# A change to a kernel

A Trainium2 kernel in raw Bass. Each change is traced through the code before it is run; then its result is given, and at the end why.

## The inputs

From the reference program:

~~~python
D_MODEL = 1024
BATCH = 1
SEQ = 256
DEPTH = 2
GRID_W = 64
CTX_LEN = 256
HEAD_DIM = 64
ATTN_SCALE = HEAD_DIM ** -0.5
BLOCK = 128
N_MIX_HEADS = D_MODEL // HEAD_DIM
A_HEADS = N_MIX_HEADS // 2
A_KV_HEADS = A_HEADS // 4
A_WINDOW = 128
B_HEADS = N_MIX_HEADS - A_HEADS
NA_KH_MAX = 8
NA_KW = 16
NA_QCOLS = 16
NA_KCOLS = 32
C_HEADS = D_MODEL // (2 * HEAD_DIM)
C_VDIM = 2 * HEAD_DIM
ROPE_THETA = 10000.0
ROPE_AXIS_DIM = HEAD_DIM // 2
FF_DIM = 256 * math.ceil(8 * D_MODEL / (3 * 256))
N_EXPERTS = 8
TOP_K = 2
EXPERT_FF = 7 * D_MODEL // 2
LN_EPS = 1e-5
N_EVEN = (DEPTH + 1) // 2
N_ODD = DEPTH // 2
DN_ALPHA = (2 * DEPTH) ** 0.25
DN_BETA = (8 * DEPTH) ** -0.25
MASK_VALUE = -1e30
A_Q = A_HEADS * HEAD_DIM
A_KV = A_KV_HEADS * HEAD_DIM
B_W = B_HEADS * HEAD_DIM
AB_SPLITS = [A_Q, A_Q + A_KV, A_Q + 2 * A_KV, A_Q + 2 * A_KV + B_W, A_Q + 2 * A_KV + 2 * B_W]
AB_IN = A_Q + 2 * A_KV + 3 * B_W
AB_OUT = A_Q + B_W
C_QK = C_HEADS * 2 * HEAD_DIM
~~~

The reference program's inputs, by name, type and shape:

~~~text
x: float32 [1, 256, 1024]
c: float32 [1, 1024]
ctx: float32 [1, 256, 1024]
c_ctx: float32 [1024]
w_mod: float32 [2, 1024, 6144]
b_mod: float32 [2, 6144]
ln_g: float32 [2, 2, 1024]
ln_b: float32 [2, 2, 1024]
w_in_ab: float32 [1, 1024, 2304]
w_out_ab: float32 [1, 1024, 1024]
sink_a: float32 [1, 8]
rpb_b: float32 [1, 8, 15, 31]
w_in_c: float32 [1, 1024, 3072]
w_out_c: float32 [1, 1024, 1024]
lam_c: float32 [1, 4, 64]
subln_c: float32 [1, 128]
w_ffn_up: float32 [1, 1024, 5632]
w_ffn_down: float32 [1, 2816, 1024]
w_router: float32 [1, 1024, 8]
w_exp_up: float32 [1, 8, 1024, 7168]
w_exp_down: float32 [1, 8, 3584, 1024]
~~~

## The kernel

This version passes the check below. Parts that the changes do not touch are left out, as marked.

~~~python
import math
from contextlib import ExitStack
import numpy as np
import concourse.bass as bass
from concourse import mybir
F32 = mybir.dt.float32
F32R = mybir.dt.float32r
U32 = mybir.dt.uint32
I32 = mybir.dt.int32
ALU = mybir.AluOpType
ACT = mybir.ActivationFunctionType
AX = mybir.AxisListType
P = 128
D = 1024
KT = D // P
SEQ = 256
CTX = 256
BLK = 4
# ... lines 19 to 21 left out
GRID_W = 64
ROWS = SEQ // GRID_W
# ... lines 24 to 33 left out
NE = 8
EFF = 3584
EFT = EFF // P
# ... lines 37 to 41 left out
CW = 2048
# ... lines 43 to 45 left out
LANE = 32
# ... lines 47 to 50 left out
ZL = 2 * GRID_W - 1
C_ID, C_ROT, C_MA, C_MB, C_COS, C_SIN, C_IOTA, C_ADD = 0, 128, 256, 768, 832, 1088, 1344, 1352
C_ALL = 1354
NS = 3
BIG = 2 * P
# ... lines 56 to 95 left out
def item_constants():
# ... lines 97 to 101 left out
    cm[:, M_SUM:M_SUM + LANE] = np.tile(np.eye(LANE, dtype=np.float32), (P // LANE, 1))
# ... lines 103 to 116 left out
def trunk(nc, x, ctx_in, vecs, consts, item_consts, w_mod, ln_g, ln_b, w_in_ab, w_out_ab, sink_a, rpb, w_in_c,
          w_out_c, lam_c, subln, w_up, w_down, w_router, w_eup, w_edown, out):
    ctx = ExitStack()
    with ctx:
        base = 16512
        def sb(name, shape, dt, off):
            return nc.alloc_sbuf_tensor_at(name, shape, dt, offset=base + off)
        def sem(name):
            return ctx.enter_context(nc.semaphore(name))
        K = 1024
        X = sb("X", [P, BLK, D], F32, 0)
# ... lines 128 to 133 left out
        CN = sb("CN", [P, C_ALL], F32, 112 * K)
# ... lines 135 to 137 left out
        VT = sb("VT", [P, 160], F32, o); o += 640
# ... lines 139 to 156 left out
        S = sb("S", [P, 2, 4, 512], F32, R0 + 58 * K)
# ... lines 158 to 168 left out
        T = sb("T", [P, 2, 512], F32, R0 + 60 * K)
        GATE = sb("GATE", [P, 2, D], F32, R0 + 64 * K)
        LNR = sb("LNR", [P, 2, D], F32, R0 + 72 * K)
        TMP = sb("TMP", [P, 512], F32, R0 + 80 * K)
# ... lines 173 to 183 stand in the diff
        CPI = len(order)
        BPI = 6 * NST
        SPI = CPI - BPI
        big_at = [q for q, o in enumerate(order) if o[0] == "big"]
        small_at = [q for q, o in enumerate(order) if o[0] != "big"]
        assert CPI % MRING == 0 and len(big_at) == BPI
        FS = sb("FS", [P, KT, NS * LANE], F32, 0)
        SEL = sb("SEL", [P, 2, 640], F32, 3 * K)
        GA = sb("GA", [P, EFT, BIG], F32, 16 * K)
        HE = sb("HE", [P, KT, BIG], F32R, 44 * K)
        LE = sb("LE", [P, KT, BIG], F32R, 52 * K)
        FE = sb("FE", [P, KT, BIG], F32, 52 * K)
        TH = sb("TH", [P, 2, 4, BIG], F32R, 44 * K)
        BH = sb("BH", [P, 2, CW], F32R, 60 * K)
        RAWA = sb("RAWA", [P, 4, CW], F32, 76 * K)
        RAWAL = sb("RAWAL", [P, 4, CW], F32R, 76 * K)
# ... lines 200 to 202 left out
        BACKR = sb("BACKR", [P, 5, 2 * P], F32R, 112 * K + 512)
# ... lines 204 to 206 left out
        RAWB = sb("RAWB", [P, MRING - 4, CW], F32, R0)
        RAWBL = sb("RAWBL", [P, MRING - 4, CW], F32R, R0)
        LNR3 = sb("LNR3", [P, 2, D], F32, 92 * K)
        GS = sb("GS", [P, NS, EFT, LANE], F32, R0 + 40 * K)
# ... lines 211 to 224 stand in the diff
        YS = sb("YS", [P, NS, 512], F32, o)
        YSH = sb("YSH", [P, NS, 512], F32R, o); o += 6144
        assert o <= R0 + 82624, o - R0
        o = 112 * K + 512 + 5 * 2 * P * 4
        ACC = [sb(f"ACC{i}", [P, 512], F32, at) for i, at in enumerate((108 * K, 110 * K, R0 + 82624, o))]
# ... lines 230 to 261 left out
        PS = ctx.enter_context(nc.psum_tensor("PS", [P, 8, 512], F32))
        fbias = nc.dram_tensor("bias_rows", [B_HEADS * DR, GRID_W, ZL], F32, kind="Internal").ap()
        ident = CN[:, C_ID:C_ID + P]
# ... lines 265 to 283 left out
        for st in range(FT // 2):
# ... lines 285 to 305 left out
        for part in (("mod", 0), ("mod", 1), ("mod", 2), ("weight", 0), ("mod", 3), ("weight", 1),
                     ("mod", 4), ("mod", 5), ("mod", 6), ("mod", 7)):
# ... lines 308 to 328 left out
        def kview(kind, t):
            k = {"s": 8, "m": 4, "h": 2}[kind]
            return t[:, 0:CW // 2 if kind == "h" else CW].rearrange("p (k n) -> p k n", k=k)
# ... lines 332 to 407 left out
        s_fev = sem("gathered_modulated_by_vector")
# ... lines 409 to 427 left out
        s_gev = sem("gathered_modulated")
        s_heh = sem("gathered_hi_ready")
        s_he = sem("gathered_split")
        s_bhi = sem("big_weights_hi_ready")
        s_blo = sem("big_weights_lo_ready")
        s_bused = sem("big_chunk_used")
        s_sused = sem("small_chunk_used")
        s_bsil = sem("big_silu_done")
        s_bmul = sem("big_product_ready")
        s_btp = sem("big_product_transposed")
        s_bga = sem("big_product_copied")
        s_th = sem("big_product_hi_ready")
# ... lines 440 to 446 stand in the diff
        s_gtp = sem("return_matrix_in_psum")
        s_gtc = sem("return_matrix_ready")
        s_sc2 = sem("scattered_in_psum")
        s_myd = sem("expert_out_added")
# ... lines 451 to 454 left out
        s_ylo = sem("weighted_out_lo_ready")
# ... lines 456 to 571 left out
        def expert_raw(q):
            slot = q % MRING
            return RAWA[:, slot, :] if slot < 4 else RAWB[:, slot - 4, :]
        def expert_low(q):
            slot = q % MRING
            return RAWAL[:, slot, :] if slot < 4 else RAWBL[:, slot - 4, :]
        def expert_landed(q, i):
            return s_mland[q % MRING], i * (16 * CPI // MRING) + 16 * (q // MRING + 1)
        def chunk_used(q, i):
# ... lines 581 to 583 left out
                ahead = 1
            if q in big_at:
                return s_bused, i * BPI + ((ahead - 1) * BPI + big_at.index(q) + 1)
# ... lines 587 to 594 stand in the diff
            eng.wait_ge(s_tab, 1)
            return eng.value_load(TAB[0:1, 0:1], min_val=1, max_val=NE - 1)
        @block.sync
        def _(sp):
# ... lines 599 to 601 left out
            def load_tokens(half):
                cols = slice(half * 512, (half + 1) * 512)
                for b in range(2):
                    sp.dma_start(X[:, b, cols], ctx_in[0, b * P:(b + 1) * P, cols]).then_inc(s_x[half], 16)
                    sp.dma_start(X[:, 2 + b, cols], x[0, b * P:(b + 1) * P, cols]).then_inc(s_x[half], 16)
# ... lines 607 to 611 left out
            for what, c in loads:
# ... lines 613 to 617 left out
                else:
                    kind, src = chunks[c]
                    sp.dma_start(kview(kind, raw(what, c)), src).then_inc(landed(what, c)[0], 16)
                if (what, c) == ("weight", 1):
# ... lines 622 to 624 left out
            def load_experts(i, phase):
                e = {}
                for q, (who, what, st, h) in enumerate(order):
                    if (what == "d") != (phase == "down"):
                        continue
                    if who not in e:
                        n = 3 if who == "big" else who
                        e[who] = sp.value_load(TAB[0:1, bass.ds(i + (TE + n * NI), 1)], min_val=0, max_val=NE - 1)
                    if q >= MRING or not isinstance(i, int):
                        sp.wait_ge(*chunk_used(q - MRING, i))
# ... lines 635 to 641 stand in the diff
            with sp.Fori(0, last_i) as i:
                load_experts(i, "down")
                load_experts(i + 1, "up")
# ... lines 645 to 648 left out
            for n, (b, half) in enumerate(((2, 0), (2, 1), (3, 0), (3, 1))):
                cols = slice(half * 512, (half + 1) * 512)
                sp.wait_ge(s_fin, n + 1)
                sp.dma_start(out[0, (b - 2) * P:(b - 1) * P, cols], X[:, b, cols]).then_inc(s_out, 16)
            sp.wait_ge(s_out, 64)
        @block.gpsimd
        def _(gp):
            gp.memset(ZP[:, :], 0.0).then_inc(s_zp, 1)
            gp.memset(ZERO[:, :], 0.0).then_inc(s_zero, 1)
            gp.memset(ST[:, :, 2:LANE], 0.0).then_inc(s_stz, 1)
# ... lines 659 to 671 left out
            for r in range(ROWS):
                for kr in range(ROWS):
                    src = fb[kr - r + ROWS - 1][:, GRID_W - 1:GRID_W - 1 + GRID_W * (ZL - 1)]
                    src = src.rearrange("h (c y) -> c h y", y=ZL - 1)[:, :, 0:GRID_W]
# ... lines 676 to 678 left out
            for p in range(3):
# ... lines 680 to 685 left out
                if p == 2:
# ... lines 687 to 689 left out
                    gp.dma_start(WR[:, :, 0:NE], w_router[0].rearrange("(k p) e -> p k e", p=P)).then_inc(s_wr, 16)
# ... lines 691 to 702 left out
        def _(pe):
            mm = nc.tensor.matmul
            def mm3(ps, ah, al, bh, bl, start, stop):
                mm(ps, ah, bh, start=start, stop=False)
                mm(ps, ah, bl, start=False, stop=False)
                return mm(ps, al, bh, start=False, stop=stop)
# ... lines 709 to 711 left out
            def mod_columns(n, bank):
                pe.wait_ge(s_modrow, n + 1)
                for j in range(4):
                    at = (mod_block(n) * 4 + j) * 2
# ... lines 716 to 787 left out
            def h_halves():
                for n, b in enumerate(ln_blocks(0)):
# ... lines 790 to 795 left out
                    for dt in range(KT):
                        bank, at = half_place(1, turn, dt)
# ... lines 798 to 801 left out
            def turn_latents(n):
# ... lines 803 to 807 left out
                for dt in range(KT):
                    bank, at = half_place(2, 0, dt)
# ... lines 810 to 813 left out
            def turn_context(part):
# ... lines 815 to 819 left out
                for dt in range(4 * part, 4 * part + 4):
                    bank, at = half_place(2, 1, dt)
# ... lines 822 to 930 left out
            def attention0():
                gs = groups[0]
                pe.wait_ge(s_qdr, NT0)
                pe.wait_ge(s_rope, N_ROPE0)
                def scores(gi, b, g, units):
                    nk = n_keys(0, b)
                    for j in units:
# ... lines 938 to 940 left out
                        qt, half, kt = head_of(0, g, j)
# ... lines 942 to 987 left out
            def attention1():
                pe.wait_ge(s_qdr, NT0 + NT1)
                pe.wait_ge(s_rope, N_ROPE)
                def scores(i):
                    gi, (b, g) = NG0 + i, groups[1][i]
                    for j in range(4):
                        if i >= 1:
                            pe.wait_ge(s_exp, 4 * (gi - 1) + j + 1)
                        qt, half, kt = head_of(1, g, j)
# ... lines 997 to 1135 left out
            def router():
# ... lines 1137 to 1163 left out
                mm(PS[:, 2, 8:16], one, MASKS[:, 0, :], start=False, stop=True).then_inc(s_rk, 1)
                pe.wait_ge(s_pr, 1)
                mm(PS[0:NC, 3, 16:24], one[0:NC, 0:NC], CMPR, start=True, stop=True).then_inc(s_nd, 1)
                pe.wait_ge(s_pp, 1)
                mm(PS[0:NC, 3, 24:25], tri[0:NC, 0:NC], PRES, start=True, stop=True).then_inc(s_ix, 1)
# ... lines 1169 to 1171 left out
                mm(PS[0:1, 3, 72:72 + n], CM[0:NC, M_E:M_E + 1], CHOICE, start=True, stop=True).then_inc(s_tb, 1)
# ... lines 1173 to 1184 left out
            def gather(i, dt):
                if dt >= 2:
                    pe.wait_ge(s_gev, i * KT + (dt - 1))
# ... lines 1188 to 1191 left out
            def scatter_split(bank, b, n, start, last_half=False):
                hi = YAH[:, n, :] if n < 2 else YSH[:, n - 2, :]
                lo = YLB[:, n, :] if last_half else YLO[:, n, :] if n < 4 else YLX[:, :]
                at = BACKR[:, n, b * P:(b + 1) * P]
# ... lines 1196 to 1201 left out
            def scatter_last(sources):
                for bank, b in ((7, 0), (1, 1)):
                    for n in sources:
                        if n == 1 + NS:
                            mm(PS[:, bank, :], BACKR[:, n, b * P:(b + 1) * P].bitcast(F32), YS[:, n - 2, :], start=False,
# ... lines 1207 to 1210 left out
            def experts():
# ... lines 1212 to 1215 left out
                for dt in range(KT):
                    gather_small(dt)
                pe.wait_ge(s_selb, 1)
                for dt in range(KT):
# ... lines 1220 to 1286 stand in the diff
                        last.then_inc(s_gtp, 1)
                    def big_down(nh, st):
                        n = nh * NST + st
                        a = 4 * NST + n
                        pe.wait_ge(s_tl, i * (2 * NST) + (n + 1))
                        if n == 0:
                            pe.wait_ge(s_bsil, i * (2 * NST) + 2 * NST)
                        pe.wait_ge(s_blo, i * BPI + (BPI + a + 1))
                        wh, wl = kview("m", BH[:, a % 2, :]), kview("m", expert_low(big_at[a]))
                        for k in range(4):
                            for s in range(2):
                                sl = slice(s * P, (s + 1) * P)
                                last = mm3(PS[:, 2 * nh + s, :], TH[:, n % 2, k, sl], TL[:, n % 2, k, sl],
                                           wh[:, k, :], wl[:, k, :], st == 0 and k == 0, st == NST - 1 and k == 3)
                        last.then_inc(s_bused, 1)
# ... lines 1302 to 1310 stand in the diff
                            pe.wait_ge(s_ylo, i * 10 + (1, 2, 5)[j])
                        pe.wait_ge(*expert_landed(q, i))
                        w = kview("m", expert_raw(q))
                        for k in range(4):
                            last = mm(PS[k * LANE:(k + 1) * LANE, 4 + j, :], GS[:, j, st * 4 + k, :], w[:, k, :],
                                      start=(st == 0), stop=(st == NST - 1))
                        last.then_inc(s_sused, 1)
                    def up():
                        if first:
                            pe.wait_ge(s_gfs, 2)
# ... lines 1321 to 1372 stand in the diff
                                big_turn(NST - 1, 1)
                            small_down(0, st, 2, more)
                        for st in range(NST):
# ... lines 1376 to 1378 left out
                            if st == 1:
                                pe.wait_ge(s_back01, i + 1)
                                pe.wait_ge(s_ylo, i * 10 + 5)
# ... lines 1382 to 1384 left out
                        for st in range(NST):
                            small_down(1, st, 2, more)
                            if more and st < 4:
                                if st == 0:
                                    pe.wait_ge(s_sel, i + 2)
                                    pe.wait_ge(s_selb, i + 2)
                                    pe.wait_ge(s_myd, i * 4 + 2)
                                gather(i + 1, 2 * st)
                                gather(i + 1, 2 * st + 1)
                            if not more and st == 3:
                                pe.wait_ge(s_myd, i * 4 + 1)
                                pe.wait_ge(s_ylo, i * 10 + 7)
                                scatter_last((0, 1))
                            if not more and st == 5:
                                pe.wait_ge(s_ylo, i * 10 + 9)
                                scatter_last((2, 3))
                        if not more:
                            pe.wait_ge(s_ylo, i * 10 + 10)
# ... lines 1403 to 1422 left out
        def _(act):
# ... lines 1424 to 1498 left out
            def attention0():
                gs = groups[0]
# ... lines 1501 to 1535 left out
            def attention1():
# ... lines 1537 to 1547 left out
                def squares(i):
                    q, g = i // 4, i % 4
                    act.wait_ge(s_osb, i + 1)
                    for h in range(2):
                        at = 2 * g + h
# ... lines 1553 to 1582 left out
            def gates(p):
                n = (0, 4, 8, 10)[p]
                for s in ((0, 1) if p < 2 else (1,)):
                    for half in range(2):
                        act.wait_ge(s_gps, n + 1)
                        dst = GATE3 if p == 3 else GATE[:, s, :]
# ... lines 1589 to 1600 left out
            def modulate(h, turn, dts):
                l, seg = h // 2, 3 * (h % 2)
                half, toks = half_tokens(h, turn)
                for dt in dts:
                    act.wait_ge(s_hps, h_before[h] + turn * KT + min(dt // 2 * 2 + 2, KT))
                    bank, at = half_place(h, turn, dt)
# ... lines 1607 to 1686 left out
            fn(LSUM[:, :], PS[:, 4, 0:SEQ], ACT.Copy).then_inc(s_ll, 1)
# ... lines 1688 to 1691 left out
            def gathered(i, dt):
# ... lines 1693 to 1696 left out
                fn(FS[:, dt, :], ps[:, BIG:SLOTS], ACT.Identity, bias=shift, scale=scale).then_inc(s_gev, 1)
            def gathered_hi(i, kh):
                act.wait_ge(s_gev, i * KT + 4 * (kh + 1))
                half = slice(4 * kh, 4 * kh + 4)
                fn(HE[:, half, :], FE[:, half, :], ACT.Copy).then_inc(s_heh, 1)
            def out_hi(j, nh, i):
                if nh == 0:
                    act.wait_ge(s_back01, i + 1)
                if j == "big":
                    act.wait_ge(s_bused, i * BPI + (4 * NST + (nh + 1) * NST))
# ... lines 1707 to 1709 left out
                else:
                    act.wait_ge(*small_used(j, "d", NST - 1, nh, i))
# ... lines 1712 to 1723 left out
            act.wait_ge(*expert_landed(big_at[0], 0))
            fn(BH[:, 0, :], expert_raw(big_at[0]), ACT.Copy).then_inc(s_bhi, 1)
            for kh in range(2):
                for dt in (4 * kh, 4 * kh + 1):
                    act.wait_ge(s_gat, 4 * kh + 2)
                    fn(FE[:, dt, :], PS[:, dt // 2, dt % 2 * BIG:(dt % 2 + 1) * BIG], ACT.Identity,
                       bias=MODC[:, 1, 24 + dt, 0:1], scale=MODC[:, 1, 32 + dt, 0:1]).then_inc(s_gev, 2)
                act.wait_ge(s_fev, 2 * kh + 2)
                gathered_hi(0, kh)
            last_i = last_load(act)
            def phases(i):
                def big_hi(a):
                    act.wait_ge(*expert_landed(big_at[a], i))
                    if a >= 2 or not isinstance(i, int):
# ... lines 1738 to 1744 stand in the diff
                        fn(MT[:, s, :], PS[:, s, :], ACT.Silu).then_inc(s_bsil, 1)
                def big_copy(st, s):
                    act.wait_ge(s_btp, i * (2 * NST) + (2 * st + s + 1))
                    fn(GA[:, 4 * st:4 * st + 4, s * P:(s + 1) * P],
                       PS[:, big_turn_bank(st, s), :].rearrange("p (k q) -> p k q", k=4), ACT.Copy).then_inc(s_bga, 1)
                def big_product_hi(n):
                    st = n % NST
                    act.wait_ge(s_bused, i * BPI + (4 * NST + max(n - 1, 0)))
# ... lines 1753 to 1767 stand in the diff
                    fn(BACK[:, 2 * part:2 * part + n, :],
# ... lines 1769 to 1797 stand in the diff
                        for st in range(NST):
                            n = nh * NST + st
                            if (nh, st) == (1, 0):
                                for j in (0, 1, "big", 2):
                                    out_hi(j, 0, i)
# ... lines 1803 to 1808 stand in the diff
                                big_product_hi(n + 1)
                    if not more:
                        for n in range(4):
# ... lines 1812 to 1817 left out
                    out_hi("big", 1, i)
# ... lines 1819 to 1834 left out
        def _(dve):
# ... lines 1836 to 1854 left out
            for l in range(DEPTH):
                for seg in (1, 4):
                    at = VT[:, l * 48 + seg * 8:l * 48 + seg * 8 + 8]
# ... lines 1858 to 1940 left out
            def attention0():
                gs = groups[0]
                n_sink = [0]
                dve.wait_ge(s_zero, 1)
                def front(gi, b, g):
                    nk = n_keys(0, b)
                    two = b >= 2
                    for j in range(4):
# ... lines 1949 to 1953 left out
                        if two:
                            add = CN[:, C_MA + (b - 2) * SEQ:C_MA + (b - 1) * SEQ] if g < 2 else \
# ... lines 1956 to 2016 left out
            def attention1():
# ... lines 2018 to 2053 left out
                def block_lo(q):
                    b = 2 + q
                    for half in range(2):
                        dve.wait_ge(s_oth, NG0 + 2 * q + half + 1)
                        dst = slice(half * 4, half * 4 + 4)
# ... lines 2059 to 2340 left out
            def last_sums(i):
# ... lines 2342 to 2352 left out
                v.scalar_tensor_tensor(YS[:, NS - 1, :], PS[:, 3 + NS, :], SLOTW(1 + NS), gate, ALU.mult, ALU.mult)\
                    .then_inc(s_ylo, 1)
                for n in range(2):
# ... lines 2356 to 2360 left out
                    v.tensor_scalar(SV[:, n:n + 1], MV[:, n, 1:2], EPS, None, ALU.add).then_inc(s_var, 1)
                dve.wait_ge(s_lnr3, 32)
                for n in range(2):
# ... lines 2364 to 2367 left out
                    for h in range(2):
                        cols = slice(h * 512, (h + 1) * 512)
                        v.scalar_tensor_tensor(X[:, 2 + n, cols], X[:, 2 + n, cols], RS[:, n:n + 1], LNR3[:, 1, cols],
                                               ALU.mult, ALU.add).then_inc(s_fin, 1)
# ... lines 2372 to 2379 left out
            def gathered_odd(kh):
                for dt in (4 * kh + 2, 4 * kh + 3):
                    dve.wait_ge(s_gat, 4 * kh + 4)
                    v.tensor_scalar(FE[:, dt, :], PS[:, dt // 2, dt % 2 * BIG:(dt % 2 + 1) * BIG],
                                    MODC[:, 1, 32 + dt, 0:1], MODC[:, 1, 24 + dt, 0:1], ALU.mult, ALU.add)\
                        .then_inc(s_fev, 1)
# ... lines 2386 to 2394 left out
            def phases(i):
                first = isinstance(i, int)
                def big_lo(a):
                    dve.wait_ge(s_bhi, i * BPI + (a + 1))
                    v.tensor_tensor(expert_low(big_at[a]), expert_raw(big_at[a]), BH[:, a % 2, :].bitcast(F32),
                                    ALU.subtract).then_inc(s_blo, 1)
                def big_product(st):
                    dve.wait_ge(s_bused, i * BPI + (4 * st + 4))
                    for s in range(2):
                        dve.wait_ge(s_bsil, i * (2 * NST) + (2 * st + s + 1))
                        if st >= 1:
                            dve.wait_ge(s_btp, i * (2 * NST) + (2 * (st - 1) + s + 1))
                        v.tensor_tensor(AF[:, s, :], MT[:, s, :], PS[:, 2 + s, :], ALU.mult).then_inc(s_bmul, 1)
# ... lines 2408 to 2454 stand in the diff
                    for nh in range(2):
                        for st in range(NST):
                            n = nh * NST + st
# ... lines 2458 to 2460 left out
                            if n + 1 < 2 * NST:
                                big_lo(4 * NST + n + 1)
# ... lines 2463 to 2490 left out
INPUTS = ["x", "ctx", "vecs", "consts", "item_consts", "w_mod", "ln_g", "ln_b", "w_in_ab", "w_out_ab", "sink_a", "rpb_b",
          "w_in_c", "w_out_c", "lam_c", "subln_c", "w_ffn_up", "w_ffn_down", "w_router", "w_exp_up", "w_exp_down"]
def in_chunks(w, axes):
    w = w.transpose(axes)
    return np.ascontiguousarray(w).reshape(*w.shape[:-2], CW)
def kernel(**inputs):
    import concourse.bacc as bacc
    from concourse.bass_utils import run_bass_kernel_spmd
    given = {k: np.ascontiguousarray(v) for k, v in inputs.items()}
    given["vecs"] = np.concatenate([given["b_mod"].reshape(-1, P), given["c"].reshape(-1, P),
                                    given["c_ctx"].reshape(-1, P)]
# ... lines 2502 to 2508 stand in the diff
    nc = bacc.Bacc("TRN2", target_bir_lowering=False, num_devices=1)
    arrays, args = {}, []
    for name in INPUTS:
        a = given[name]
# ... lines 2513 to 2517 left out
~~~

## The check

Each version is built for the chip and then run in the instruction-level simulator with its race detector on. The run must end, and the outputs must be finite and agree with the reference within bounds. A version can fail by a data race, a semaphore race, a deadlock, NaN or inf, wrong values, a read of memory that it has not written, or a refusal by the build. The simulator fills memory that was never written with NaN and refuses most reads of bytes that still belong to an earlier tile.

## Change 1, to the kernel above

~~~diff
--- before.py
+++ after.py
@@ -173,11 +173,10 @@
         WR = sb("WR", [P, KT, LANE], F32, 113 * K)
         LSUM = sb("LSUM", [P, SEQ], F32, R0 + 48 * K)
         NST = EFT // 4
-        up_order = [(0, "g", 0), (0, "g", 1), (1, "g", 0), ("big", "g", 0),
-                    (1, "g", 1), (2, "g", 0), (2, "g", 1), ("big", "g", 1),
-                    (0, "u", 0), (0, "u", 1), (1, "u", 0), ("big", "u", 0),
-                    (1, "u", 1), (2, "u", 0), (2, "u", 1), ("big", "u", 1)]
-        order = [(who, what, st, kh) for st in range(NST) for who, what, kh in up_order]
+        up_order = [(0, 0), (0, 1), ("big", 0), (0, 2), (0, 3), (1, 0), ("big", 1), (1, 1),
+                    (1, 2), (1, 3), ("big", 2), (2, 0), (2, 1), (2, 2), ("big", 3), (2, 3)]
+        UPI = NS * NST
+        order = [(who, "u", st, kq) for st in range(NST) for who, kq in up_order]
         order += [(who, "d", st, 0) for st in range(NST) for who in (0, 1, "big", 2)]
         order += [(who, "d", st, 1) for st in range(NST) for who in (0, "big", 1)]
         order += [(2, "d", st, 1) for st in range(NST)]
@@ -211,14 +210,14 @@
         o = R0 + 40 * K + 4 * NS * EFT * LANE
         MT = sb("MT", [P, 2, 512], F32, o); o += 4096
         AF = sb("AF", [P, 2, 512], F32, o); o += 4096
-        TL = sb("TL", [P, 2, 4, BIG], F32R, o - 8192)
+        TL = sb("TL", [P, 2, 4, BIG], F32R, 52 * K)
         SSIL = sb("SSIL", [P, NS, P], F32, o); o += 4 * NS * P
         assert o <= R0 + 60 * K
         CM = sb("CM", [P, CM_ALL], F32, R0 + 60 * K)
         o = R0 + 60 * K + 4 * CM_ALL + (-4 * CM_ALL) % 32
         SR = sb("SR", [P, 368], F32, o); o += 4 * 368
         TAB = sb("TAB", [1, 96], I32, o); o += 4 * 96
-        SST = sb("SST", [P, 3, 512], F32, o)
+        SST = sb("SST", [P, 3, 256], F32, o)
         YLX = sb("YLX", [P, 512], F32R, o); o += 6144
         YA = sb("YA", [P, 2, 512], F32, o)
         YAH = sb("YAH", [P, 2, 512], F32R, o); o += 4096
@@ -440,7 +439,6 @@
         s_tl = sem("big_product_split")
         s_sev = sem("small_sums_copied")
         s_stp = sem("small_sums_transposed")
-        s_sadd = sem("small_lanes_added")
         s_ssil = sem("small_silu_done")
         s_smul = sem("small_product_ready")
         s_y = sem("expert_out_copied")
@@ -587,8 +585,8 @@
             return s_sused, i * SPI + (ahead * SPI + small_at.index(q) + 1)
         def big_turn_bank(st, s):
             return 7 if (st, s) == (NST - 1, 1) else 6
-        def turn_bank(n):
-            return 7 - n % 2
+        def sum_bank(n):
+            return 5 - n % 2
         def small_used(who, what, st, h, i):
             return s_sused, i * SPI + (SPI + small_at.index(order.index((who, what, st, h))) + 1)
         def last_load(eng):
@@ -635,7 +633,7 @@
                     if what == "d":
                         src = w_edown[bass.ds(e[who], 1), h, st]
                     else:
-                        src = w_eup[bass.ds(e[who], 1), int(what == "u"), st, h]
+                        src = w_eup[bass.ds(e[who], 1), st, h]
                     sp.dma_start(expert_raw(q), src.rearrange("e p n -> p (e n)")).then_inc(s_mland[q % MRING], 16)
             load_experts(0, "up")
             last_i = last_load(sp)
@@ -1220,67 +1218,70 @@
                     gather_big(dt)
                 def phases(i):
                     first = isinstance(i, int)
-                    def big_up(st, what, kh):
-                        a = 4 * st + 2 * (what == "u") + kh
-                        if st == 0 and what == "g":
-                            pe.wait_ge(s_he, i * 2 + (kh + 1))
-                        if st >= 1 and kh == 0:
-                            pe.wait_ge(s_bsil if what == "g" else s_bmul, i * (2 * NST) + 2 * st)
+                    def big_up(st, kq):
+                        a = 4 * st + kq
+                        if st == 0 and kq % 2 == 0:
+                            pe.wait_ge(s_he, i * 2 + (kq // 2 + 1))
                         pe.wait_ge(s_blo, i * BPI + (BPI + a + 1))
-                        wh, wl = kview("m", BH[:, a % 2, :]), kview("m", expert_low(big_at[a]))
-                        for k in range(4):
-                            kt = kh * 4 + k
-                            for s in range(2):
-                                sl = slice(s * P, (s + 1) * P)
-                                last = mm3(PS[:, 2 * (what == "u") + s, :], HE[:, kt, sl], LE[:, kt, sl],
-                                           wh[:, k, :], wl[:, k, :], kt == 0, kt == KT - 1)
+                        wh = BH[:, a % 2, :].rearrange("p (k g n) -> p k g n", k=2, g=2)
+                        wl = expert_low(big_at[a]).rearrange("p (k g n) -> p k g n", k=2, g=2)
+                        for g in range(2):
+                            if kq == 0 and st >= 1:
+                                pe.wait_ge(s_bmul if g else s_bsil, i * (2 * NST) + 2 * st)
+                            if kq == 0 and st == 0 and g and not first:
+                                pe.wait_ge(s_ylo, i * 10 - 1)
+                            for k in range(2):
+                                kt = kq * 2 + k
+                                for s in range(2):
+                                    sl = slice(s * P, (s + 1) * P)
+                                    last = mm3(PS[:, 2 * g + s, :], HE[:, kt, sl], LE[:, kt, sl],
+                                               wh[:, k, g, :], wl[:, k, g, :], kt == 0, kt == KT - 1)
                         last.then_inc(s_bused, 1)
-                    def small_up(st, j, what, kh):
-                        n = 6 * st + 3 * (what == "u") + j
-                        q = order.index((j, what, st, kh))
-                        if kh == 0:
+                    def small_up(st, j, kq):
+                        n = NS * st + j
+                        q = order.index((j, "u", st, kq))
+                        if kq == 0:
                             if n >= 2:
-                                pe.wait_ge(s_sev, i * (6 * NST) + (n - 1))
+                                pe.wait_ge(s_sev, i * UPI + (n - 1))
                             elif not first:
-                                pe.wait_ge(s_ylo, i * 10 + (j - 4))
+                                pe.wait_ge(s_ylo, i * 10 - 3)
                         pe.wait_ge(*expert_landed(q, i))
-                        w = kview("m", expert_raw(q))
-                        for k in range(4):
-                            last = mm(PS[k * LANE:(k + 1) * LANE, 4 + n % 2, :],
-                                      FS[:, kh * 4 + k, j * LANE:(j + 1) * LANE], w[:, k, :],
-                                      start=(kh == 0), stop=(kh == 1))
+                        w = expert_raw(q).rearrange("p (k a n) -> p k a n", k=2, a=4)
+                        for k in range(2):
+                            kt = 2 * kq + k
+                            for a in range(4):
+                                last = mm(PS[a * LANE:(a + 1) * LANE, sum_bank(n), 0:256],
+                                          FS[:, kt, j * LANE:(j + 1) * LANE], w[:, k, a, :],
+                                          start=(kt == 0), stop=(kt == KT - 1))
                         last.then_inc(s_sused, 1)
                     def small_turn(n):
-                        pe.wait_ge(s_sev, i * (6 * NST) + (n + 1))
-                        if n >= 2:
-                            pe.wait_ge(s_sadd, i * (6 * NST) + (n - 1))
-                        if n % 2 == 1:
-                            if n == 7:
-                                pe.wait_ge(s_bga, i * (2 * NST) + 2)
-                            elif n in (9, 11, 15):
-                                pe.wait_ge(s_gtc, i * 3 + {9: 1, 11: 2, 15: 3}[n])
-                            elif n > 7 and n % 6 == 1:
-                                pe.wait_ge(s_bga, i * (2 * NST) + n // 6 * 2)
-                            elif n in (1, 3) and not first:
-                                pe.wait_ge(s_myd, i * 4 + (-1 if n == 1 else 0))
-                        for ht in range(4):
-                            last = nc.tensor.transpose(PS[:, turn_bank(n), ht * P:(ht + 1) * P],
-                                                       SST[:, n % 3, ht * P:(ht + 1) * P], ident)
+                        pe.wait_ge(s_sev, i * UPI + (n + 1))
+                        if n >= 1:
+                            pe.wait_ge(s_smul, i * UPI + n)
+                        for h in range(2):
+                            last = nc.tensor.transpose(PS[:, 7, h * P:(h + 1) * P],
+                                                       SST[:, n % 3, h * P:(h + 1) * P], ident)
                         last.then_inc(s_stp, 1)
                     def big_turn(st, s):
                         n = 2 * st + s
                         pe.wait_ge(s_bmul, i * (2 * NST) + (n + 1))
-                        if s == 0:
-                            pe.wait_ge(s_sadd, i * (6 * NST) + 6 * (st + 1))
-                        elif st < NST - 1:
+                        if (st, s) == (NST - 1, 1):
+                            pe.wait_ge(s_smul, i * UPI + UPI)
+                        elif n >= 1:
                             pe.wait_ge(s_bga, i * (2 * NST) + n)
+                        elif not first:
+                            pe.wait_ge(s_myd, i * 4)
+                        if s == 0 and st in (1, 2):
+                            pe.wait_ge(s_gtc, i * 3 + (st + 1))
                         for k in range(4):
                             last = nc.tensor.transpose(PS[:, big_turn_bank(st, s), k * P:(k + 1) * P], AF[:, s, k * P:(k + 1) * P], ident)
                         last.then_inc(s_btp, 1)
                     def back_turn(part):
                         if part == 0:
                             pe.wait_ge(s_selg, i + 1)
-                        pe.wait_ge(s_sadd, i * (6 * NST) + (8, 10, 14)[part])
+                        pe.wait_ge(s_bga, i * (2 * NST) + (2, 2, 4)[part])
+                        if part >= 1:
+                            pe.wait_ge(s_gtc, i * 3 + part)
                         for m in range(4 * part, min(4 * part + 4, 10)):
                             last = nc.tensor.transpose(PS[:, 6, m % 4 * P:(m % 4 + 1) * P],
                                                        SEL[:, m % 2, m // 2 * P:(m // 2 + 1) * P], ident)
@@ -1302,9 +1303,9 @@
                     def small_down(nh, st, j, more):
                         q = order.index((j, "d", st, nh))
                         if nh == 0:
-                            pe.wait_ge(s_smul, i * (3 * NST) + (3 * st + j + 1))
+                            pe.wait_ge(s_smul, i * UPI + (NS * st + j + 1))
                             if st == 0 and j < 2:
-                                pe.wait_ge(s_sev, i * (6 * NST) + (6 * NST - 1 + j))
+                                pe.wait_ge(s_sev, i * UPI + (UPI - 1 + j))
                             if st == 0 and j == 2:
                                 pe.wait_ge(s_bga, i * (2 * NST) + 2 * NST - 1)
                         elif st == 0:
@@ -1321,52 +1322,49 @@
                         else:
                             pe.wait_ge(s_gev, i * KT + KT)
                         for st in range(NST):
-                            n = 6 * st
-                            small_up(st, 0, "g", 0)
-                            small_up(st, 0, "g", 1)
+                            n = NS * st
+                            small_up(st, 0, 0)
+                            small_up(st, 0, 1)
                             if st >= 1:
                                 small_turn(n - 1)
-                            small_up(st, 1, "g", 0)
-                            big_up(st, "g", 0)
-                            small_turn(n)
+                            big_up(st, 0)
+                            small_up(st, 0, 2)
                             if st == 0 and not first:
                                 pe.wait_ge(s_ylo, i * 10)
                                 scatter_half(0, 6, True)
                             if st >= 1:
                                 big_turn(st - 1, 0)
-                            small_up(st, 1, "g", 1)
+                            small_up(st, 0, 3)
                             if st >= 1:
                                 big_turn(st - 1, 1)
-                            small_up(st, 2, "g", 0)
-                            small_up(st, 2, "g", 1)
-                            big_up(st, "g", 1)
-                            small_turn(n + 1)
-                            small_up(st, 0, "u", 0)
-                            small_up(st, 0, "u", 1)
-                            small_turn(n + 2)
+                            small_up(st, 1, 0)
+                            small_turn(n)
+                            big_up(st, 1)
+                            small_up(st, 1, 1)
                             if st == 0 and not first:
-                                pe.wait_ge(s_sadd, i * (6 * NST) + 2)
+                                pe.wait_ge(s_myd, i * 4 - 1)
                                 scatter_half(1, 6, True)
                             if st == 1:
                                 back_turn(0)
                             if st == 2:
                                 back_turn(2)
-                            small_up(st, 1, "u", 0)
-                            big_up(st, "u", 0)
-                            small_turn(n + 3)
-                            small_up(st, 1, "u", 1)
-                            small_up(st, 2, "u", 0)
+                            small_up(st, 1, 2)
+                            small_up(st, 1, 3)
+                            big_up(st, 2)
+                            small_up(st, 2, 0)
+                            small_turn(n + 1)
                             if st == 1:
                                 back_turn(1)
-                            small_up(st, 2, "u", 1)
-                            big_up(st, "u", 1)
-                            small_turn(n + 4)
+                            small_up(st, 2, 1)
+                            small_up(st, 2, 2)
+                            big_up(st, 3)
+                            small_up(st, 2, 3)
                     def down(more):
                         for st in range(NST):
                             small_down(0, st, 0, more)
                             small_down(0, st, 1, more)
                             if st == 0:
-                                small_turn(6 * NST - 1)
+                                small_turn(UPI - 1)
                             big_down(0, st)
                             if st == 0:
                                 big_turn(NST - 1, 0)
@@ -1738,7 +1736,7 @@
                         act.wait_ge(s_bused, i * BPI + (a - 1))
                     fn(BH[:, a % 2, :], expert_raw(big_at[a]), ACT.Copy).then_inc(s_bhi, 1)
                 def big_silu(st):
-                    act.wait_ge(s_bused, i * BPI + (4 * st + 2))
+                    act.wait_ge(s_bused, i * BPI + (4 * st + 4))
                     if st >= 1:
                         act.wait_ge(s_bmul, i * (2 * NST) + 2 * st)
                     for s in range(2):
@@ -1753,15 +1751,17 @@
                     if n < NST:
                         act.wait_ge(s_bga, i * (2 * NST) + (2 * st + 2))
                     fn(TH[:, n % 2, :, :], GA[:, 4 * st:4 * st + 4, :], ACT.Copy).then_inc(s_th, 1)
-                def small_copy(st, at):
-                    n = 6 * st + at
-                    act.wait_ge(*small_used(at % 3, "gu"[at // 3], st, 1, i))
+                def small_copy(st, j):
+                    n = NS * st + j
+                    act.wait_ge(*small_used(j, "u", st, 3, i))
                     if n >= 3:
-                        act.wait_ge(s_stp, i * (6 * NST) + (n - 2))
-                    fn(SST[:, n % 3, :], PS[:, 4 + n % 2, :], ACT.Copy).then_inc(s_sev, 1)
+                        act.wait_ge(s_stp, i * UPI + (n - 2))
+                    fn(SST[:, n % 3, :], PS[:, sum_bank(n), 0:256], ACT.Copy).then_inc(s_sev, 1)
                 def small_silu(st, j):
-                    act.wait_ge(s_sadd, i * (6 * NST) + (6 * st + j + 1))
-                    fn(SSIL[:, j, :], SSIL[:, j, :], ACT.Silu).then_inc(s_ssil, 1)
+                    act.wait_ge(s_stp, i * UPI + (NS * st + j + 1))
+                    fn(SSIL[:, j, :].rearrange("p (h a t) -> p h a t", h=2, a=2),
+                       PS[:, 7, 0:256].rearrange("p (h a t) -> p h a t", h=2, a=4)[:, :, 0:2, :], ACT.Silu)\
+                        .then_inc(s_ssil, 1)
                 def back_copy(part):
                     act.wait_ge(s_gtp, i * 3 + (part + 1))
                     n = 2 if part < 2 else 1
@@ -1769,29 +1769,28 @@
                        PS[:, 6, 0:n * 2 * P].rearrange("p (n q) -> p n q", n=n), ACT.Copy).then_inc(s_gtc, 1)
                 def up():
                     for st in range(NST):
-                        small_copy(st, 0)
+                        if st >= 1:
+                            small_silu(st - 1, 2)
                         big_hi(4 * st + 1)
                         if st >= 1:
                             big_copy(st - 1, 0)
+                        small_copy(st, 0)
+                        if st >= 1:
                             big_copy(st - 1, 1)
+                        big_hi(4 * st + 2)
                         small_silu(st, 0)
-                        small_copy(st, 1)
-                        small_copy(st, 2)
-                        big_hi(4 * st + 2)
-                        big_silu(st)
-                        small_silu(st, 1)
-                        small_copy(st, 3)
+                        big_hi(4 * st + 3)
                         if st == 1:
                             back_copy(0)
                         if st == 2:
                             back_copy(2)
-                        small_silu(st, 2)
-                        big_hi(4 * st + 3)
-                        small_copy(st, 4)
+                        small_copy(st, 1)
+                        big_hi(4 * st + 4)
+                        small_silu(st, 1)
                         if st == 1:
                             back_copy(1)
-                        small_copy(st, 5)
-                        big_hi(4 * st + 4)
+                        big_silu(st)
+                        small_copy(st, 2)
                     big_product_hi(0)
                 def down(more):
                     for nh in range(2):
@@ -1803,6 +1802,7 @@
                             if n + 1 < 2 * NST:
                                 big_hi(4 * NST + n + 1)
                             if n == 0:
+                                small_silu(NST - 1, 2)
                                 big_copy(NST - 1, 0)
                                 big_copy(NST - 1, 1)
                             if n + 1 < 2 * NST:
@@ -2408,47 +2408,31 @@
                 def big_product_lo(n):
                     st = n % NST
                     dve.wait_ge(s_th, i * (2 * NST) + (n + 1))
-                    if n == 0:
-                        dve.wait_ge(s_bmul, i * (2 * NST) + 2 * NST)
-                    if n == 1:
-                        dve.wait_ge(s_btp, i * (2 * NST) + 2 * NST)
                     v.tensor_tensor(TL[:, n % 2, :, :], GA[:, 4 * st:4 * st + 4, :], TH[:, n % 2, :, :].bitcast(F32),
                                     ALU.subtract).then_inc(s_tl, 1)
-                def small_add(n, dst):
-                    dve.wait_ge(s_stp, i * (6 * NST) + (n + 1))
-                    v.tensor_reduce(dst, PS[:, turn_bank(n), :].rearrange("p (k l t) -> p k t l", k=4, l=4), AX.X, ALU.add)\
-                        .then_inc(s_sadd, 1)
-                def small_gate(st, j):
-                    if st >= 1:
-                        dve.wait_ge(s_smul, i * (3 * NST) + (3 * (st - 1) + j + 1))
-                    small_add(6 * st + j, SSIL[:, j, :].rearrange("p (k t) -> p k t", k=4))
                 def small_product(st, j):
-                    gs = GS[:, j, 4 * st:4 * st + 4, :]
-                    small_add(6 * st + 3 + j, gs)
-                    dve.wait_ge(s_ssil, i * (3 * NST) + (3 * st + j + 1))
-                    dve.wait_ge(s_sadd, i * (6 * NST) + (6 * st + 3 + j + 1))
-                    v.tensor_tensor(gs, gs, SSIL[:, j, :].rearrange("p (k t) -> p k t", k=4),
+                    dve.wait_ge(s_ssil, i * UPI + (NS * st + j + 1))
+                    v.tensor_tensor(GS[:, j, 4 * st:4 * st + 4, :].rearrange("p (a h) t -> p h a t", h=2),
+                                    PS[:, 7, 0:256].rearrange("p (h a t) -> p h a t", h=2, a=4)[:, :, 2:4, :],
+                                    SSIL[:, j, :].rearrange("p (h a t) -> p h a t", h=2, a=2),
                                     ALU.mult).then_inc(s_smul, 1)
                 def up():
                     for st in range(NST):
                         if st >= 1:
                             small_product(st - 1, 2)
                         big_lo(4 * st + 1)
-                        small_gate(st, 0)
                         if st == 0 and not first:
                             add_back(1, 6, i * 4 - 1)
                         big_lo(4 * st + 2)
-                        small_gate(st, 1)
-                        small_gate(st, 2)
+                        small_product(st, 0)
                         if st == 0 and not first:
                             add_back(3, 6, i * 4)
                         big_lo(4 * st + 3)
-                        small_product(st, 0)
-                        big_product(st)
-                        small_product(st, 1)
-                        big_lo(4 * st + 4)
                         if st == 0:
                             select_weighted(i)
+                        big_lo(4 * st + 4)
+                        small_product(st, 1)
+                        big_product(st)
                     big_product_lo(0)
                     small_product(NST - 1, 2)
                 def down(more):
@@ -2502,7 +2486,8 @@
                                    + [given[n][l, j].reshape(-1, P) for l, j in ((0, 0), (0, 1), (1, 0))
                                       for n in ("ln_g", "ln_b")], axis=0)
     given["w_mod"] = in_chunks(given["w_mod"].reshape(DEPTH, 2, 4, P, NB_MOD, 512), (0, 4, 1, 3, 2, 5))
-    given["w_exp_up"] = in_chunks(given["w_exp_up"].reshape(NE, 2, 4, P, 2, EFF // 512, 512), (0, 4, 5, 1, 3, 2, 6))
+    w = given["w_exp_up"].reshape(NE, 4, 2, P, 2, EFF // 512, 512).transpose((0, 5, 1, 3, 2, 4, 6))
+    given["w_exp_up"] = np.ascontiguousarray(w).reshape(NE, EFF // 512, 4, P, CW)
     given["w_exp_down"] = in_chunks(given["w_exp_down"].reshape(NE, EFF // 512, 4, P, 2, 512), (0, 4, 1, 3, 2, 5))
     given["consts"] = shape_constants()
     given["item_consts"] = item_constants()
~~~

### Trace

1. The diff, in order.
 - `up_order` becomes 16 entries of (who, kq), and `UPI = NS * NST`.
 - TL moves to 52K.
 - SST shrinks to 256 columns per slot.
 - `s_sadd` is removed.
 - `turn_bank` becomes `sum_bank(n) = 5 - n % 2`.
 - The `w_eup` index becomes `[e, st, h]`.
 - PE changes: `big_up` (banks 0-3 in one chunk), `small_up` (banks 5/4, columns 0:256), `small_turn` (bank 7), `big_turn`, `back_turn`, `small_down` waits, and the schedule.
 - ACT changes: `big_silu`, `small_copy`, `small_silu`, and the schedule.
 - DVE changes: waits leave `big_product_lo`, `small_add` and `small_gate` go, `small_product` reads bank 7.
 - Host: `w_exp_up` gets a new layout.

2. Counts. NST = 28/4 = 7. Up has 112 chunks and down has 28 + 21 + 7 = 56, so CPI = 168. Big chunks are 4*7 + 14 = 42 = BPI, and SPI = 126. These equal the old totals. The PE order in stage st is (0,0),(0,1),big0,(0,2),(0,3),(1,0),big1,(1,1),(1,2),(1,3),big2,(2,0),(2,1),(2,2),big3,(2,3), the same as `up_order`. The ring follows consumption.

3. Host layout. The axes NE, kq, k, P, g, st, n go through (0,5,1,3,2,4,6) to NE, st, kq, P, k, g, n. One row is 2*2*512 = 2048 = CW. The big view `(k g n)` matches. The small view `(k a n)` with a=4 gives 256 columns; a=0,1 are the g halves and a=2,3 the u halves. All eight kt add into quadrant a, with start at kt=0, so no lane addition remains. The Trainium skill (PSUM) states that the first matmul's clear covers bank × written quadrants, so quadrant a's start spares the others.

4. Turned layout. The transpose of block h puts hidden unit a*256 + h*128 + p at column h*128 + a*32 + t of bank 7. The GS tile index is then 2a+h, as `"p (a h) t -> p h a t"` names it. Shapes are [128,2,2,32] on all three operands, with one PSUM and one SBUF input for VectorE. The values agree.

5. Does TL at 52K overwrite LE, or get overwritten by FE? TL is 8192 bytes, 52K-60K. `big_product_lo(0)` waits for `s_th`, and `big_product_hi(0)` waits for s_bused at 28, after the last LE read. The next item's gathers stand on PE after all `big_down` calls, and the FE evacuation follows the gather. Closed for the printed tensors.

6. Do the removed MT/AF waits matter? TL no longer covers them. AF in the next item is written after s_bused of its fourth chunk, which PE issues after `big_turn(6,1)`; matmuls complete in order. For MT, ACT's `big_copy(6,1)` follows s_btp at 14, which follows s_bmul at 14. Closed.

7. SST. Slots are 1024 bytes; copy n waits for s_stp at n-2 from n=3. YLX covers slots 0 and 1 now. Turns 18 and 19 have finished by the time DVE writes YLX, through s_ssil. Closed.

8. Bank 7. Turn n waits for s_smul at n, and product n waits for s_ssil, so both readers are done. `big_turn(6,1)` waits for s_smul at 21. SSIL reuse rides on the same chain.

9. Bank 6. `big_turn(0,0)` waits for s_myd at 4i when not first. `back_turn(0)` waits for s_bga at 2, `back_turn(1)` for s_gtc at 1, `big_turn(1,0)` for s_gtc at 2, `back_turn(2)` for s_bga at 4 and s_gtc at 2, and `big_turn(2,0)` for s_gtc at 3. Down writes bank 6 after s_bga at 13. Each reader is closed.

10. Banks 4/5. Up n waits for s_sev at n-1. At the end, copy 19 (bank 4) is covered by count 20 and copy 20 (bank 5) by count 21. At the next item both n=0 and n=1 wait for s_ylo at 10i-3, the stronger of the two old values, as the swap of banks requires.

11. Is there a cycle? In stage 3, ACT's `small_silu(2,2)` needs s_stp at 9; PE turns n=8 after two chunks, with s_sev at 9 already given. `big_hi(13)` needs s_bused at 12. `big_copy(2,0)` needs the turn after big0, whose low half `big_lo(12)` ended stage 2. `small_silu(3,0)` needs s_smul at 9, from DVE's first step. `big_lo(14)` follows `big_hi(14)`, which needs big0 only. At the end, s_ssil at 21 comes after `small_turn(20)` in down, whose PE predecessors need s_sev at 20 and 21 and s_smul at 1 and 2. No cycle appears. Add-backs in stage 0 also advance: the first scatter precedes big1, the second precedes big2.

12. Banks 2/3 at the first stage of a later item: the new wait for s_ylo at 10i-1 precedes g=1. The order of the ninth increment is in left-out lines; the value fits the old waits.

13. Banks 2/3 at the first item. The prologue evacuates the gathers from `PS[:, dt // 2, ...]`: dt 4,5 lie in bank 2 and dt 6,7 in bank 3. ACT reads dt 0,1, then runs `gathered_hi(0, 0)`, and only then reads dt 4,5. The old `big_up(0,"g",0)` wrote banks 0/1 after s_he at 1, and the u chunks wrote banks 2/3 after the g chunk that waits for s_he at 2. Now `big_up(0, 0)` waits for `s_he` at 1 and, inside the same chunk, g=1 writes `PS[:, 2 * g + s, :]`, banks 2/3, with start. The added guard says `and not first`, so it gives nothing here.

14. Does something else close it? Count 1 of s_he can follow from `gathered_hi(0,0)`, issued before ACT's reads of dt 4,5. `s_gfs` at 2 concerns the small gathered columns; its place is left out. `s_blo` for chunk 0 would order the reads only if DVE split that chunk after its second gathered half. ACT makes the chunk's high part before either half. DVE's order is in left-out lines. The landing waits concern DMA only. No printed wait orders ACT's bank 2 reads, or DVE's bank 3 reads in `gathered_odd(1)`, before PE's g=1 writes. The skill's PSUM page treats a TensorE write beside a ScalarE or VectorE access in one bank × quadrant as a collision.

15. Weighing. Layout, deadlock and later-item checks close. The exposed access is the first item's write to banks 2 and 3 while the second half of the gathered tokens may still be read there. The residual doubt is the unseen position of DVE's first low split. The forecast is an unordered PSUM access.

Verdict before the run: it fails with a data race (chance of passing: 35 in 100).

### Result

The version failed with a data race.

~~~text
PsumBankConflict: PSUM bank conflict (core 0): PE WRITE(PS) and the earlier Activation READ(PS) both use PSUM bank 2, partitions 0-31, and nothing orders them: the earlier instruction is Activation instruction #496 and engine PE is only synchronized with Activation instructions through #494.
Prior Instruction I-14217 : ACT Activation out=[dt.float32@FE_98_set+1280:[[2048, 128], [1, 256]]] in=[dt.float32@PS_set+1280:[[4096, 128], [1, 256]], dt.float32@MODC_60_set+154:[[192, 128], [1, 1]], dt.float32@MODC_60_set+170:[[192, 128], [1, 1]], 0] func=ActivationFunctionType.Identity  update:S[gathered_modulated]+=2
Current Instruction I-8036 :  PE Matmult out=[dt.float32@PS_set+1024:[[4096, 128], [1, 512]]] in=[dt.float32r@BH_100_set+512:[[4096, 128], [1, 512]], dt.float32r@HE_96_set:[[2048, 128], [1, 128]]] start_tensor_calc=True stop_tensor_calc=False tile_size=(128, 128) tile_position=(0, 0) 
~~~

## Trying a fix

Steps 13 and 14 found it: Activation #496 reads bank 2 at PS+1280 (dt 5), and PE's write at PS+1024 from BH+512 is g=1 of `big_up(0, 0)`, synchronized through #494 only. Repair: `s_he` at 2 before g=1, covering both engines' reads.

~~~diff
--- before.py
+++ after.py
@@ -1229,4 +1229,6 @@
                             if kq == 0 and st >= 1:
                                 pe.wait_ge(s_bmul if g else s_bsil, i * (2 * NST) + 2 * st)
+                            if kq == 0 and st == 0 and g:
+                                pe.wait_ge(s_he, i * 2 + 2)
                             if kq == 0 and st == 0 and g and not first:
                                 pe.wait_ge(s_ylo, i * 10 - 1)
~~~

`gathered_hi(0, 1)` waits for `s_gev` at 8 and `s_fev` at 4, so the second split likely orders the bank 2 and bank 3 reads before g=1. The printed `up` bodies of ACT and DVE hold no gathered split, so the wait should need nothing that PE issues later. A hidden second fault in the new schedule or the left-out lines is the main risk; a pass is more likely than not. Chance of passing: 77 in 100.

The patched version passed the check.

The pass confirms that `s_he` at 2, whose increment stands in left-out lines, orders the reads. The patch cures the fault and adds more order than needed. It also waits for the second half's split and runs on later items, where no fault was shown. It gives up the overlap of that split with the g=1 pass. The patched version was not run on a chip.

## Why change 1 failed

The deciding rule is that PE's first write to a PSUM bank and quadrant has to be ordered after every ScalarE or VectorE read of the old contents there, in the first item too. Before the change, the u chunks came after the g chunk that waits for `s_he` at 2. On a chip, by the Trainium skill's PSUM page, a TensorE write meeting a ScalarE read in one bank and quadrant raises an error and mostly spoils the read; a write that comes first overwrites tokens not yet read.

The trace in hindsight. The forecast was right, and for the real cause. The result settles the doubt in step 14 for bank 2: no wait in left-out lines ordered the dt 5 read. Bank 3 against DVE is not named by the message; the patched version orders those reads too, through `s_fev` at 4 and the second split. Step 11 is loose in one place: `big_lo(12)` does not end stage 2 on DVE, since `small_product(2, 1)` and `big_product(2)` follow it there; its counts and its placement of the two scatters hold. Recounted for step 2: 112 + 56 = 168, 28 + 14 = 42, 168 - 42 = 126. Step 8 leaves out turn 0, which has no wait on `s_smul`; on a later item its order after the earlier readers of bank 7 rests partly on left-out lines. Steps 12 and 14 rested on left-out lines, step 5 partly on the unprinted gather waits, and step 7 on the unprinted write of YLX.

To carry over. When a reordering makes one matmul chunk write banks that a later chunk used to write, check, on the first pass as well as in the loop's steady state, that the waits ahead of those writes, direct or through other engines, still cover every earlier reader of those banks, the prologue's included.
